# A change to a kernel

A Trainium2 kernel in Tile for eight cores. Each change is traced through the code before it is run; then its result is given, and at the end why.

## The reference

~~~python
import jax, jax.numpy as jnp
from jax import lax
import numpy as np
D_MODEL = 1024
BATCH = 1
SEQ = 1024
DEPTH = 1
HEAD_DIM = 64
RET_HEADS = 8
DSA_HEADS = 8
RET_WIDTH = RET_HEADS * HEAD_DIM
DSA_WIDTH = DSA_HEADS * HEAD_DIM
MIX_WIDTH = RET_WIDTH + DSA_WIDTH
IDX_HEADS = 8
IDX_DIM = 64
TOPK_MAX = 256
RET_CHUNK = 128
Q_BLOCK = 128
D_FF = 2816
CONV_WIDTH = 3
ROPE_THETA = 10000.0
EPS = 1e-6
IN_SIZES = (RET_WIDTH, RET_WIDTH, RET_WIDTH, RET_WIDTH,
            DSA_WIDTH, HEAD_DIM, HEAD_DIM,
            IDX_HEADS * IDX_DIM, IDX_DIM, IDX_HEADS)
IN_WIDTH = 4 * RET_WIDTH + DSA_WIDTH + 2 * HEAD_DIM + IDX_HEADS * IDX_DIM + IDX_DIM + IDX_HEADS
kernel_name = "hymba_retention_dsa_convglu_sandwich"
def rms_norm(x, g):
    xf = x.astype(jnp.float32)
    y = xf * lax.rsqrt(jnp.mean(xf * xf, axis=-1, keepdims=True) + EPS)
    return (y * g.astype(jnp.float32)).astype(x.dtype)
def rope_tables(seq_len, dim):
    inv = ROPE_THETA ** (-jnp.arange(0, dim, 2, dtype=jnp.float32) / dim)
    ang = jnp.arange(seq_len, dtype=jnp.float32)[:, None] * inv[None, :]
    return jnp.cos(ang), jnp.sin(ang)
def apply_rope(x, cos, sin):
    shape = (cos.shape[0],) + (1,) * (x.ndim - 3) + (cos.shape[1],)
    c = cos.reshape(shape)
    s = sin.reshape(shape)
    xf = x.astype(jnp.float32)
    x1, x2 = jnp.split(xf, 2, axis=-1)
    return jnp.concatenate([x1 * c - x2 * s, x2 * c + x1 * s], axis=-1).astype(x.dtype)
def split_columns(p):
    pts, acc = [], 0
    for n in IN_SIZES[:-1]:
        acc += n
        pts.append(acc)
    return jnp.split(p, pts, axis=-1)
def retention(q, k, v, gate):
    B, S, H, d = q.shape
    C = RET_CHUNK
    N = S // C
    f32 = jnp.float32
    log_g = jnp.log(1.0 - 2.0 ** (-5.0 - jnp.arange(H, dtype=f32)))
    qf = q.astype(f32).reshape(B, N, C, H, d)
    kf = (k.astype(f32) * d ** -0.5).reshape(B, N, C, H, d)
    vf = v.astype(f32).reshape(B, N, C, H, d)
    pos = jnp.arange(C, dtype=f32)
    diff = pos[:, None] - pos[None, :]
    decay_in = jnp.where(diff >= 0, jnp.exp(log_g[:, None, None] * jnp.maximum(diff, 0.0)), 0.0)
    scores = jnp.einsum('bnchd,bnmhd->bnhcm', qf, kf) * decay_in[None, None]
    inner = jnp.einsum('bnhcm,bnmhd->bnchd', scores, vf)
    zeta = jnp.exp(log_g[:, None] * (C - 1.0 - pos)[None, :])
    chunk_state = jnp.einsum('bnmhk,hm,bnmhv->bnhkv', kf, zeta, vf)
    chunk_decay = jnp.exp(log_g * C)[None, :, None, None]
    def step(R, s):
        return chunk_decay * R + s, R
    _, prev = lax.scan(step, jnp.zeros((B, H, d, d), f32), jnp.moveaxis(chunk_state, 1, 0))
    prev = jnp.moveaxis(prev, 0, 1)
    xi = jnp.exp(log_g[:, None] * (pos + 1.0)[None, :])
    cross = jnp.einsum('bnchk,bnhkv,hc->bnchv', qf, prev, xi)
    o = (inner + cross).reshape(B, S, H, d)
    o = o * lax.rsqrt(jnp.mean(o * o, axis=-1, keepdims=True) + EPS)
    o = o * jax.nn.silu(gate.astype(f32).reshape(B, S, H, d))
    return o.reshape(B, S, H * d).astype(q.dtype)
def dsa_attention(q, k, v, qi, ki, wi):
    B, S, H, d = q.shape
    k_sel = min(TOPK_MAX, S // 4)
    NB = S // Q_BLOCK
    wi = wi * (IDX_HEADS ** -0.5 * IDX_DIM ** -0.5)
    def to_blocks(a):
        return jnp.moveaxis(a.reshape((B, NB, Q_BLOCK) + a.shape[2:]), 1, 0)
    key_pos = jnp.arange(S, dtype=jnp.int32)
    def block_fn(args):
        qb, qib, wib, blk = args
        t = blk * Q_BLOCK + jnp.arange(Q_BLOCK, dtype=jnp.int32)
        rel = jax.nn.relu(jnp.einsum('bthe,bse->bths', qib, ki))
        iscore = jnp.einsum('bths,bth->bts', rel, wib).astype(jnp.float32)
        causal = key_pos[None, :] <= t[:, None]
        iscore = jnp.where(causal[None], iscore, -jnp.inf)
        _, sel = lax.top_k(iscore, k_sel)
        valid = sel <= t[None, :, None]
        k_g = jax.vmap(lambda kb, ib: kb[ib])(k, sel)
        v_g = jax.vmap(lambda vb, ib: vb[ib])(v, sel)
        logits = jnp.einsum('bthd,btkd->bhtk', qb, k_g).astype(jnp.float32) * d ** -0.5
        logits = jnp.where(valid[:, None], logits, -1e30)
        p = jax.nn.softmax(logits, axis=-1).astype(v.dtype)
        return jnp.einsum('bhtk,btkd->bthd', p, v_g)
    out = lax.map(block_fn, (to_blocks(q), to_blocks(qi), to_blocks(wi),
                             jnp.arange(NB, dtype=jnp.int32)))
    return jnp.moveaxis(out, 0, 1).reshape(B, S, H * d)
def causal_dwconv(h, w, b):
    S = h.shape[1]
    hp = jnp.pad(h, ((0, 0), (CONV_WIDTH - 1, 0), (0, 0)))
    y = b
    for j in range(CONV_WIDTH):
        y = y + hp[:, j:j + S] * w[j]
    return y
def setup_float32(seed: int = 0) -> dict:
    key = jax.random.key(0)
    ks = jax.random.split(key, 11)
    f32 = jnp.float32
    nrm = lambda k, shape, scale: jax.random.normal(k, shape, f32) * scale
    gain = lambda k: 1.0 + 0.02 * jax.random.normal(k, (DEPTH, D_MODEL), f32)
    return {
        "x": jax.random.normal(ks[0], (BATCH, SEQ, D_MODEL), f32),
        "mix_norm_pre": gain(ks[1]),
        "mix_norm_post": gain(ks[2]),
        "w_in": nrm(ks[3], (DEPTH, D_MODEL, IN_WIDTH), D_MODEL ** -0.5),
        "w_out": nrm(ks[4], (DEPTH, MIX_WIDTH, D_MODEL), MIX_WIDTH ** -0.5),
        "ffn_norm_pre": gain(ks[5]),
        "ffn_norm_post": gain(ks[6]),
        "w_up": nrm(ks[7], (DEPTH, D_MODEL, 2 * D_FF), D_MODEL ** -0.5),
        "conv_w": nrm(ks[8], (DEPTH, CONV_WIDTH, 2 * D_FF), CONV_WIDTH ** -0.5),
        "conv_b": nrm(ks[9], (DEPTH, 2 * D_FF), 0.01),
        "w_down": nrm(ks[10], (DEPTH, D_FF, D_MODEL), D_FF ** -0.5),
    }
def reference_float32(x, mix_norm_pre, mix_norm_post, w_in, w_out, ffn_norm_pre, ffn_norm_post,
              w_up, conv_w, conv_b, w_down):
    B, S, _ = x.shape
    cos_h, sin_h = rope_tables(S, HEAD_DIM)
    cos_i, sin_i = rope_tables(S, IDX_DIM)
    h = x
    for l in range(DEPTH):
        hn = rms_norm(h, mix_norm_pre[l])
        proj = hn @ w_in[l]
        rq, rk, rv, rg, aq, ak, av, iq, ik, iw = split_columns(proj)
        rq = apply_rope(rq.reshape(B, S, RET_HEADS, HEAD_DIM), cos_h, sin_h)
        rk = apply_rope(rk.reshape(B, S, RET_HEADS, HEAD_DIM), cos_h, sin_h)
        rv = rv.reshape(B, S, RET_HEADS, HEAD_DIM)
        ret_out = retention(rq, rk, rv, rg)
        aq = apply_rope(aq.reshape(B, S, DSA_HEADS, HEAD_DIM), cos_h, sin_h)
        ak = apply_rope(ak, cos_h, sin_h)
        iq = apply_rope(iq.reshape(B, S, IDX_HEADS, IDX_DIM), cos_i, sin_i)
        ik = apply_rope(ik, cos_i, sin_i)
        att_out = dsa_attention(aq, ak, av, iq, ik, iw)
        mixed = jnp.concatenate([ret_out, att_out], axis=-1) @ w_out[l]
        h = h + rms_norm(mixed, mix_norm_post[l])
        hn = rms_norm(h, ffn_norm_pre[l])
        up = causal_dwconv(hn @ w_up[l], conv_w[l], conv_b[l])
        g, u = jnp.split(up, 2, axis=-1)
        ffn = (jax.nn.silu(g) * u) @ w_down[l]
        h = h + rms_norm(ffn, ffn_norm_post[l])
    return h
_drawn_inputs = setup_float32
def setup_float32(seed=0):
    import zlib
    import numpy as np
    out = dict(_drawn_inputs(seed))
    spreads = {}
    factors = {'mix_norm_post': 3.387, 'ffn_norm_pre': 3.242, 'ffn_norm_post': 4.76, 'conv_b': 6.842}
    for name, (base, spread) in spreads.items():
        noise = np.random.default_rng([zlib.crc32(name.encode()), seed]).standard_normal(out[name].shape)
        drawn = base * np.exp(spread * noise) if base else spread * noise
        out[name] = __import__('jax').numpy.asarray(drawn.astype(out[name].dtype))
    for name, factor in factors.items():
        out[name] = (out[name] * factor).astype(out[name].dtype)
    return out
def setup_inputs():
    return {k: jnp.asarray(v).astype(jnp.bfloat16) for k, v in setup_float32(0).items()}
def reference(**inputs):
    out = reference_float32(**{k: v.astype(jnp.float32) for k, v in inputs.items()})
    return jax.tree.map(lambda v: v.astype(jnp.bfloat16), out)
~~~

## The kernel

This version passes the check below. Parts that the changes do not touch are left out, as marked.

~~~python
import contextlib
import numpy as np
import ml_dtypes
import concourse.bass as bass
from concourse import mybir
from concourse.replica_groups import PhysicalAddress, get_dma_mask_from_physical, logical_to_physical_core_id
BF = mybir.dt.bfloat16
F16 = mybir.dt.float16
F32 = mybir.dt.float32
ALU = mybir.AluOpType
# ... lines 11 to 21 stand in the diff
    inv = np.float32(10000.0) ** (-np.arange(0, 64, 2, dtype=np.float32) / np.float32(64))
    ang = np.arange(1024, dtype=np.float32)[:, None] * inv[None]
    lg = np.log(1.0 - 2.0 ** (-5.0 - np.arange(8, dtype=np.float64)))
    loc = np.arange(128, dtype=np.float64)
    rows = np.zeros((1024, C_END), np.float32)
    rows[:, C_COS:C_COS + 32] = np.cos(ang)
    rows[:, C_SIN:C_SIN + 32] = np.sin(ang)
    for n in range(8):
        sl = slice(n * 128, (n + 1) * 128)
        rows[sl, C_XI:C_XI + 8] = np.exp(lg[None] * (loc[:, None] + 1.0))
        rows[sl, C_KAP:C_KAP + 8] = np.exp(-lg[None] * (loc[:, None] + 1.0)) * 64 ** -0.5
        rows[sl, C_BASE] = 128.0 * n
        t = n * 128 + loc
        rows[sl, C_BRK] = 1.0 / np.maximum(t + 1 - 255, 1.0)
        rows[sl, C_BRK + 1] = 1.0 / 256
        rows[sl, C_CAP] = np.where(t < 256, -1e29, 3e38)
        if n > 0:
            rows[sl, C_HALO + n - 1] = 1.0
        for m in range(n):
            for pr in range(4):
                for half in range(2):
# ... lines 43 to 54 stand in the diff
    phys = logical_to_physical_core_id(first, arm.node_id_4)
    return PhysicalAddress.from_phys(phys, node_id=arm.node_id_4)
def eight(src, dst):
    mask, n = get_dma_mask_from_physical(src, dst), 0
    for b in range(16):
        if mask >> b & 1:
            n += 1
# ... lines 62 to 64 left out
def kernel(tc, ins, outs):
    nc = tc.nc
    out = outs[0]
    PE, V, A, G, S = nc.tensor, nc.vector, nc.scalar, nc.gpsimd, nc.sync
    tab_d = nc.inline_tensor(_tables(), name="rowtab")
    idh_d = nc.inline_tensor(np.eye(128, dtype=np.float16), name="identh")
    idb_d = nc.inline_tensor(np.eye(128).astype(ml_dtypes.bfloat16), name="identb")
    def after(inst, earlier, cls=mybir.DependencyClass.Sync):
        tc.add_manual_dep(inst.ins, earlier.ins.name,
                          mybir.DependencyInfo(cls, mybir.DependencyReason.DATA), reason="bulk loads in turn")
    bulk_q = []
    def bulk(o, i, behind=None):
        d = S.dma_start(out=o, in_=i)
        if len(bulk_q) >= 3:
            after(d, bulk_q[-3])
        if behind is not None:
# ... lines 81 to 87 stand in the diff
        at_cm = tc.tile_pool(name="at", bufs=1)
        at = at_cm.__enter__()
        ps_cm = tc.tile_pool(name="ps", bufs=1, space=PSUM)
        ps = ps_cm.__enter__()
        order_cm = tc.manual_schedule(engines=ORD)
        order_cm.__enter__()
        def big():
            return ps.tile([128, 1024], F32, name="big", tag="big", bufs=2)
        def sm(dt=F32):
            return ps.tile([128, 512] if dt == F32 else [128, 1024], dt, name="sm", tag="sm", bufs=4)
        A.preload_act_table_set("natural_log_exp_and_others")
# ... lines 99 to 104 stand in the diff
        A.dma_start(out=idh[:], in_=idh_d[:, :])
        tab = cst.tile([128, C_END], F32, name="tab")
        S.dma_start(out=tab[:], in_=tab_d[bass.ds(pid * 128, 128), :])
        w_in = ins["w_in"][0].rearrange("(k p) c -> p k c", p=128)
        wi = wk.tile([128, 8, 3272], BF, name="wi", tag="wbig")
        bulk(wi[:, :, 3200:3272], w_in[:, :, 3200:3272])
        bulk(wi[:, :, 2560:2688], w_in[:, :, 2560:2688])
# ... lines 112 to 117 left out
        fz = at.tile([128, 512], BF, name="fz")
        V.memset(fz[:], 0.0)
        iot = at.tile([128, 1024], F32, name="iot", tag="t4", bufs=4)
        G.iota(iot[:], [[1, 1024]], base=0, channel_multiplier=-1, allow_small_or_imprecise_dtypes=True)
        def warm(n, lhs, rhs):
            f = sm()
            for _ in range(n):
                PE.matmul(f[:], lhs, rhs, start=True, stop=True)
        def rstd(ss, n, k, name):
            t = wk.tile([128, k], F32, name=name + "a")
            A.activation(t[:], ss, ACT.Ln, scale=1.0 / n, bias=eps6[:, 0:1])
            r = wk.tile([128, k], F32, name=name + "r")
            last = A.activation(r[:], t[:], ACT.Exp, scale=-0.5)
            return r, last
        def t4(src, k0):
            p = sm(F16)
            for k in range(4):
                PE.transpose(p[:, k * 128:(k + 1) * 128], src[:, (k0 + k) * 128:(k0 + k + 1) * 128], idh[:])
            return p[:, 0:512].rearrange("p (k r) -> p k r", k=4)
        warm(11, fz[:, 0:128], fz[:])
        junk = at.tile([128, 1024], BF, name="junk")
        ss0 = at.tile([128, 1], F32, name="ss0")
        A.activation(junk[:], xb[:], ACT.Square, accum_out=ss0[:])
# ... lines 141 to 145 left out
        for c in range(2):
            V.tensor_scalar(xs[:, c * 512:(c + 1) * 512], xg[:, c * 512:(c + 1) * 512], r0[:], None, ALU.mult)
        for c in range(2):
            V.tensor_copy(hT[:, 4 * c:4 * c + 4, :], t4(xs, 4 * c))
        warm(3, fz[:, 0:128], fz[:])
        def proj(dst, c0, n):
            for k in range(8):
                PE.matmul(dst, hT[:, k, :], wi[:, k, c0:c0 + n], start=(k == 0), stop=(k == 7))
        cosb = tab[:, C_COS:C_COS + 32]
        sinb = tab[:, C_SIN:C_SIN + 32]
        def rope_mul(E, src, H, name, tag, bufs):
            t1 = at.tile([128, 2 * H, 32], F32, name=name + "t1", tag=tag, bufs=bufs)
            t2 = at.tile([128, 2 * H, 32], F32, name=name + "t2", tag=tag, bufs=bufs)
            for t, tb in ((t1, cosb), (t2, sinb)):
                if len(src.shape) == 3:
                    E.tensor_tensor(t[:], src, tb.unsqueeze(1).to_broadcast([128, 2 * H, 32]), ALU.mult)
                else:
                    E.tensor_tensor(t[:].rearrange("p (h t) d -> p h t d", t=2), src,
                                    tb.unsqueeze(1).unsqueeze(1).to_broadcast([128, H, 2, 32]), ALU.mult)
            return t1[:].rearrange("p (h t) d -> p h t d", t=2), t2[:].rearrange("p (h t) d -> p h t d", t=2)
        def rope_add(E, dst, t12):
            t1, t2 = t12
            E.tensor_tensor(dst[:, :, 0:32], t1[:, :, 0], t2[:, :, 1], ALU.subtract)
            E.tensor_tensor(dst[:, :, 32:64], t1[:, :, 1], t2[:, :, 0], ALU.add)
        def halves(p):
            return p[:, 0:512].rearrange("p (h d) -> p h d", d=32)
        def heads(p):
            return p[:, 0:512].rearrange("p (h d) -> p h d", h=8)
        pk = sm()
        proj(pk[:, 0:72], 3200, 72)
        proj(pk[:, 72:200], 2560, 128)
        pk4 = pk[:, 0:144].rearrange("p (a b) -> p a b", a=2)[:, :, 0:64].rearrange("p a (t d) -> p a t d", t=2)
        ks2 = at.tile([128, 2, 2, 64], F16, name="ks2")
        k1, k2 = rope_mul(V, pk4, 2, "kr", "t2k", 3)
        for dup in range(2):
            V.tensor_tensor(ks2[:, :, dup, 0:32], k1[:, :, 0], k2[:, :, 1], ALU.subtract)
            V.tensor_tensor(ks2[:, :, dup, 32:64], k1[:, :, 1], k2[:, :, 0], ALU.add)
# ... lines 183 to 189 stand in the diff
        payw = A.copy(pay[:, 0:256], pkt[:, 0:256])
        ev = at.tile([128, 8, 320], F16, name="ev")
        with tc.collective(replica_groups=GROUP, shared_outs=[ev[:]], sems=1) as cc:
            (recv,) = cc.sems
            inc = cc.remote_dma_broadcast_einops(ev[:], pay[:], remote_sem=recv, repeat="R p f -> S p R f")
            cc.wait_inc(recv, inc, acquire=[ev[:]])
        for i, c0 in enumerate((768, 2048, 2304, 1024, 1280, 0, 256, 1536, 1792)):
            bulk(wi[:, :, c0:c0 + 256], w_in[:, :, c0:c0 + 256], behind=payw if i == 0 else None)
        wo = cst.tile([128, 8, 1024], BF, name="wo")
        w_out = ins["w_out"][0].rearrange("(k p) c -> p k c", p=128)
        for k in range(0, 8, 2):
            bulk(wo[:, k:k + 2], w_out[:, k:k + 2])
        for i, nm in ((1, "mix_norm_post"), (2, "ffn_norm_pre"), (3, "ffn_norm_post")):
            bulk(gb[:, i], ins[nm][0:1, :].to_broadcast([128, 1024]))
        idb = cst.tile([128, 128], BF, name="idb")
        bulk(idb[:], idb_d[:, :])
# ... lines 206 to 213 left out
        wus = [None] * NCH
        def load_up(ci, pool, behind=None):
            tgu = pool.tile([128, 2, 8, 256], BF, name=f"wu{ci}", tag=f"wu{ci}")
            for gu in range(2):
                c0 = 2816 * gu + ci * 256
                bulk(tgu[:, gu], w_up[:, :, c0:c0 + 256], behind=behind)
            wus[ci] = tgu
# ... lines 221 to 226 stand in the diff
                PE.transpose(p[:, j * 128:(j + 1) * 128], src[:, 2 * j:2 * j + 2].rearrange("p a b -> p (a b)"), idh[:])
            return p[:, 0:512].rearrange("p (j r) -> p j r", j=4)
# ... lines 229 to 245 stand in the diff
        dgc = at.tile([128, 28, 128], F16, name="dgc")
# ... lines 247 to 253 stand in the diff
            p, c = units[u]
            sps = []
            for half in range(2):
                lo = 64 * half
                sp = sm()
                PE.matmul(sp[:], iqT[lo:lo + 64, p, :], ev[lo:lo + 64, 4 * c:4 * c + 4, 0:128], start=True, stop=True)
                sps.append(sp)
            ra = at.tile([128, 512], F16, name="rl", tag="rl", bufs=6)
            A.activation(ra[:], sps[0][:], ACT.Relu, scale=0.125)
            rb = at.tile([128, 512], F16, name="rl", tag="rl", bufs=6)
            V.tensor_scalar(rb[:], sps[1][:], 0.0, 0.125, ALU.max, ALU.mult)
            rls[u] = (ra, rb)
# ... lines 266 to 272 stand in the diff
            score(u)
            weigh(u - 1)
# ... lines 275 to 303 stand in the diff
        rv = at.tile([128, 8, 64], F16, name="rv")
        rg = at.tile([128, 512], F32, name="rg", tag="t2b", bufs=2)
        eg = at.tile([128, 512], F32, name="eg")
        spay = at.tile([128, 4, 64], BF, name="spay")
        sev = at.tile([128, 8, 4, 64], BF, name="sev")
        aqT = at.tile([128, 4, 128], F16, name="aqT")
        rT = at.tile([128, 2, 4, 128], F16, name="rT")
        sc0 = at.tile([128, 8, 128], F16, name="sc0")
        of = at.tile([128, 8, 64], F32, name="of", tag="t2b", bufs=2)
        st = {}
        def project(c0):
            p = sm()
            proj(p[:], c0, 512)
            return p
        def side(w):
            hs = slice(8 * w, 8 * w + 8)
            A.copy(rqk[:, hs], heads(project(512 * w)))
            rope_add(G, rqr[:, hs], rope_mul(G, rqk[:, hs].rearrange("p h (t d) -> p (h t) d", t=2), 8, f"rr{w}", "t2k", 3))
            G.tensor_tensor(rqs[:, hs], rqr[:, hs], tab[:, C_XI + 8 * w:C_XI + 8 * w + 8].unsqueeze(2).to_broadcast([128, 8, 64]), ALU.mult)
        def step_k():
            side(1)
        def step_v():
            A.copy(rv[:], heads(project(1024)))
        def step_q():
            side(0)
        def step_aq():
            A.copy(aqT[:], pe_t4(aqs))
            st["lp"] = [logits(0), logits(1)]
        def step_g():
# ... lines 333 to 341 stand in the diff
            for j in range(4):
                PE.matmul(pst[:, j * 128:(j + 1) * 128], rqs[:, 8 + 2 * j:10 + 2 * j].rearrange("p a b -> p (a b)"),
                          rv[:, 2 * j:2 * j + 2].rearrange("p a b -> p (a b)"), start=True, stop=True)
            pst3 = pst[:, 0:512].rearrange("p (j d) -> p j d", j=4)
            A.copy(spay[0:64], pst3[0:64, :, 0:64])
            A.copy(spay[64:128], pst3[64:128, :, 64:128])
            with tc.collective(replica_groups=GROUP, shared_outs=[sev[:]], sems=1) as cc:
                (recv,) = cc.sems
                inc = cc.remote_dma_broadcast_einops(sev[:].rearrange("p r j d -> p r (j d)"), spay[:].rearrange("p j d -> p (j d)"),
                                                     remote_sem=recv, repeat="R p f -> S p R f")
                cc.wait_inc(recv, inc, acquire=[sev[:]])
        def step_kT():
            A.copy(rT[:, 1], pe_t4(rqs[:, 8:16]))
        def step_qT():
            A.copy(rT[:, 0], pe_t4(rqs[:, 0:8]))
        def step_scores(half):
            scr = sm()
            lo = 64 * half
            for j in range(4):
                PE.matmul(scr[:, j * 128:(j + 1) * 128], rT[lo:lo + 64, 1, j, :], rT[lo:lo + 64, 0, j, :], start=True, stop=True)
            hs = slice(4 * half, 4 * half + 4)
            A.copy(sc0[:, hs], scr[:].rearrange("p (h c) -> p h c", h=4))
            G.tensor_tensor(sc0[:, hs], sc0[:, hs], c01[:].unsqueeze(1).to_broadcast([128, 4, 128]), ALU.mult)
        def step_prev():
            pp = sm()
            for j in range(4):
                for m in range(7):
                    PE.matmul(pp[:, j * 64:(j + 1) * 64], dgc[:, m * 4 + j, :], sev[:, m, j, :], start=(m == 0), stop=(m == 6))
            pp3 = pp[:, 0:256].rearrange("p (j d) -> p j d", j=4)
            A.copy(prev[0:64, :, 0:64], pp3[0:64])
            A.copy(prev[64:128, :, 64:128], pp3[64:128])
        def step_out():
            po = sm()
            for j in range(4):
                PE.matmul(po[:, j * 128:(j + 1) * 128], rT[:, 0, j, :], prev[:, j, :], start=True, stop=False)
                for half in range(2):
                    h = 2 * j + half
                    PE.matmul(po[:, h * 64:(h + 1) * 64], sc0[:, half * 4 + j, :], rv[:, h, :], start=False, stop=(half == 1))
            A.copy(of[:], heads(po))
            o2 = at.tile([128, 8, 64], F32, name="o2", tag="t2k", bufs=3)
            G.tensor_tensor(o2[:], of[:], of[:], ALU.mult)
            G.tensor_tensor(of[:], of[:], eg[:].rearrange("p (h d) -> p h d", h=8), ALU.mult)
            st["o2"] = o2
        def step_norm():
            oss = at.tile([128, 8], F32, name="oss")
            V.tensor_reduce(oss[:], st["o2"][:], mybir.AxisListType.X, ALU.add)
            rr, _ = rstd(oss[:], 64, 8, "rr_")
            ros = at.tile([128, 8, 64], F16, name="ros")
            G.tensor_tensor(ros[:], of[:], rr[:].unsqueeze(2).to_broadcast([128, 8, 64]), ALU.mult)
            st["ros"] = ros
# ... lines 392 to 394 left out
        ats = at.tile([128, 8, 64], F16, name="ats")
        selb = at.tile([128, 1024], BF, name="selb")
        def logits(h):
            lo = 64 * (h % 2)
            lp = big()
            for c in range(2):
                PE.matmul(lp[:, c * 512:(c + 1) * 512], aqT[lo:lo + 64, h // 2, :],
# ... lines 402 to 404 left out
        def masked(h, lp):
            lm = at.tile([128, 1024], F32, name="lm", tag="t4", bufs=4)
            V.tensor_tensor_reduce(lm[:], lp[:], selb[:], -0.125, 3e38, ALU.add, ALU.min, accum_out=mn[:, h:h + 1])
            lms[h] = lm
        def expo(h):
            pr = at.tile([128, 1024], F16, name="pr", tag="pr", bufs=2)
            A.activation(pr[:], lms[h][:], ACT.Exp, bias=mn[:, h:h + 1], scale=-1.0, accum_out=den[:, h:h + 1])
            prs[h] = pr
        def turn(h):
            pt = sm(F16)
# ... lines 415 to 421 stand in the diff
                st["pav"] = sm()
            for j in range(8):
                PE.matmul(st["pav"][:, h * 64:(h + 1) * 64], pTs[h][:, j * 128:(j + 1) * 128], ev[:, j, 256:320],
                          start=(j == 0), stop=(j == 7))
        def scale_out(c):
# ... lines 427 to 448 stand in the diff
            turn(h)
            if h + 2 < 8:
# ... lines 451 to 484 stand in the diff
        def load_dn(j0):
            bulk(wd[:, j0:j0 + 2], w_dn[:, j0:j0 + 2])
        for j0 in range(0, 14, 2):
# ... lines 488 to 514 stand in the diff
        r2, r2i = rstd(tot2, 1024, 1, "r2")
        pc = sm(BF)
        PE.transpose(pc[:, 0:88], cA[:], idb[0:88, 0:88])
        PE.transpose(pc[:, 128:216], cB[:], idb[0:88, 0:88])
        cv = cst.tile([128, 4, 44], F32, name="cv")
        A.copy(cv[:, 0:2], pc[:, 0:88].rearrange("p (a t) -> p a t", a=2))
        A.copy(cv[:, 2:4], pc[:, 128:216].rearrange("p (a t) -> p a t", a=2))
        hs = ff.tile([128, 1024], F16, name="hs")
        h2T = ff.tile([128, 8, 130], F16, name="h2T")
        hp = ff.tile([128, 8, 2], F16, name="hp")
        for c in range(2):
            V.tensor_scalar(hs[:, HALVES[c]], hg[:, HALVES[c]], r2[:], None, ALU.mult)
        for c in range(2):
            p = t4(hs, 4 * c)
# ... lines 529 to 538 stand in the diff
            if n % 2 == 1 or n == 0:
# ... lines 540 to 559 stand in the diff
            pu = pf_pool.tile([128, 512], F32, name="pu", tag="pu", bufs=6)
            res = []
            for gu in range(2):
                dst = pu[:, gu * 130:gu * 130 + 130]
                for k in range(8):
                    PE.matmul(dst, w[:, gu, k, jj * 128:(jj + 1) * 128], h2T[:, k, :], start=(k == 0), stop=(k == 7))
# ... lines 566 to 572 stand in the diff
                res.append(y)
            sg = ff.tile([128, 128], F32, name="sg", tag="sg", bufs=4)
            silu = A.activation(sg[:], res[0][:], ACT.Silu)
            hh = ff.tile([128, 128], BF, name="hh", tag="hh", bufs=7)
            G.tensor_tensor(hh[:], sg[:], res[1][:], ALU.mult)
            pend.append((j, hh))
            if len(pend) > LAG:
                d = pend.pop(0)
# ... lines 581 to 597 stand in the diff
            G.memset(oev[:], 0.0)
            oevs.append(oev)
        for i, (c0, n) in enumerate(PIECES):
            ob = ff.tile([128, n], BF, name=f"ob{i}")
            V.scalar_tensor_tensor(ob[:], t3[:, c0:c0 + n], r3[:], h1[:, c0:c0 + n], ALU.mult, ALU.add)
            obs.append(ob)
        with tc.collective(replica_groups=GROUP, shared_outs=[o[:] for o in oevs], sems=len(PIECES)) as cc:
            for arm in tc.SwitchCoreId([mybir.EngineType.Pool]):
                rank = arm.logical % 8
                if rank > 0:
                    pa = root_of(arm)
                    for i in range(len(PIECES)):
                        cc.remote_dma(oevs[i][:, rank], obs[i][:], remote_sem=cc.sems[i], pid=pa.pnc, routing_id=pa.rid,
                                      dma_engine_mask=eight(arm.pa.phys, pa.phys))
                else:
                    cc.wait_entry_barrier(synchronizes=[o[:] for o in oevs])
                    for i in range(len(PIECES)):
                        cc.wait_inc(cc.sems[i], 56, acquire=[oevs[i][:]])
        for i, (c0, n) in enumerate(PIECES):
            o = out[0].rearrange("(r p) f -> p r f", p=128)[:, :, c0:c0 + n]
            S.dma_start(out=o[:, 1:8], in_=oevs[i][:, 1:8])
            A.dma_start(out=o[:, 0], in_=obs[i][:])
~~~

## The check

Each version is built for the chip and then run in the instruction-level simulator with its race detector on. The run must end, and the outputs must be finite and agree with the reference within bounds. A version can fail by a data race, a semaphore race, a deadlock, NaN or inf, wrong values, a read of memory that it has not written, or a refusal by the build. The simulator fills memory that was never written with NaN and refuses most reads of bytes that still belong to an earlier tile. Tile gives a tile its slot at its first write; tiles of one tag take their slots in the order in which the code first writes them, while other ready work may be reordered; a deadlock over slots is found when the kernel is built.

## Change 1, to the kernel above

~~~diff
--- before.py
+++ after.py
@@ -11,11 +11,11 @@
 ACT = mybir.ActivationFunctionType
 PSUM = bass.MemoryType.PSUM
 GROUP = [list(range(8))]
-ROUNDS = 8
+ROUNDS = 7
 HALF = -512.0
 NEG = -1e30
 C_COS, C_SIN, C_XI, C_KAP, C_BASE, C_BRK, C_CAP, C_HALO, C_COEF, C_W, C_END = (
-    0, 32, 64, 72, 80, 81, 83, 84, 92, 124, 124 + 8 * ROUNDS)
+    0, 32, 64, 72, 80, 81, 83, 84, 92, 124, 124 + 15 * ROUNDS)
 def input_shard_spec():
     return {"x": (None, ("core_a", "core_b", "hbm"), None)}
 def _tables():
@@ -43,12 +43,14 @@
                     c = np.exp(lg[2 * pr + half] * 128.0 * (n - m))
                     a = n * 128 + half * 64
                     rows[a:a + 64, C_COEF + m * 4 + pr] = c
-    for s in range(2):
-        for r in range(ROUNDS):
-            w = 3.0 ** -(r + 1)
-            c = C_W + (s * ROUNDS + r) * 4
-            rows[:, c:c + 2] = (1 - 2 * s) * w
-            rows[:, c + 2] = w * (4 / 3 if s else (-1.0 if r + 1 == ROUNDS else -2 / 3))
+    for r in range(ROUNDS):
+        w = 4.0 ** -(r + 1)
+        for s, (sign, i) in enumerate(((1, 1), (-1, 2), (1, 3))):
+            c = C_W + (s * ROUNDS + r) * 5
+            rows[:, c:c + 3] = sign * w
+            rows[:, c + 3] = -sign * w * (0.75 * i if r + 2 < ROUNDS else 0.5)
+            if r + 1 == ROUNDS:
+                rows[:, c:c + 4] = 2 * w, 0, 0, -2 * w
     return rows
 def root_of(arm):
     first = arm.logical - arm.logical % 8
@@ -81,7 +83,7 @@
             after(d, behind)
         bulk_q.append(d)
         return d
-    ORD = {mybir.EngineType.PE, mybir.EngineType.Activation, mybir.EngineType.DVE}
+    ORD = {mybir.EngineType.PE, mybir.EngineType.Activation, mybir.EngineType.DVE, mybir.EngineType.SP}
     with contextlib.ExitStack() as es:
         cst = es.enter_context(tc.tile_pool(name="cst", bufs=1))
         wk = es.enter_context(tc.tile_pool(name="wk", bufs=1))
@@ -99,6 +101,7 @@
         xb = wk.tile([128, 1024], BF, name="xb")
         S.dma_start(out=xb[:], in_=ins["x"][0])
         pid = S.partition_id()
+        pidv = V.partition_id()
         gb = cst.tile([128, 4, 1024], BF, name="gb")
         A.dma_start(out=gb[:, 0], in_=ins["mix_norm_pre"][0:1, :].to_broadcast([128, 1024]))
         idh = cst.tile([128, 128], F16, name="idh")
@@ -183,7 +186,7 @@
         pay = at.tile([128, 320], F16, name="pay")
         A.copy(pay[:, 256:320], pk[:, 136:200])
         iws = at.tile([128, 8], F32, name="iws")
-        A.mul(iws[:], pk[:, 64:72], 8 ** -0.5)
+        A.copy(iws[:], pk[:, 64:72])
         pkt = sm(F16)
         for a in range(2):
             PE.transpose(pkt[:, a * 128:(a + 1) * 128], ks2[:, a].rearrange("p a b -> p (a b)"), idh[:])
@@ -221,6 +224,11 @@
         NRES = 4
         for ci in range(NRES):
             load_up(ci, cst)
+        def pe_t2(src, j0):
+            p = sm(F16)
+            for j in range(2):
+                PE.transpose(p[:, j * 128:(j + 1) * 128], src[:, 2 * (j0 + j):2 * (j0 + j) + 2].rearrange("p a b -> p (a b)"), idh[:])
+            return p[:, 0:256].rearrange("p (j r) -> p j r", j=2)
         def pe_t4(src):
             p = sm(F16)
             for j in range(4):
@@ -229,17 +237,24 @@
         pq = sm()
         proj(pq[:, 0:512], 2688, 512)
         maskb = at.tile([128, 1024], BF, name="maskb")
+        wmx = at.tile([128, 1], F32, name="wmx")
+        V.tensor_reduce(wmx[:], iws[:], mybir.AxisListType.X, ALU.max, apply_absolute_value=True)
+        V.tensor_scalar(wmx[:], wmx[:], 8.0, 1e-20, ALU.mult, ALU.add)
+        V.reciprocal(wmx[:], wmx[:])
+        V.tensor_scalar(iws[:], iws[:], wmx[:], None, ALU.mult)
         V.tensor_scalar(maskb[:], iot[:], tab[:, C_BASE:C_BASE + 1], NEG, ALU.is_gt, ALU.mult)
         c01 = cst.tile([128, 128], F16, name="c01")
         V.tensor_scalar(c01[:], iot[:, 0:128], 0.0, None, ALU.is_ge)
         iqs = at.tile([128, 8, 64], F16, name="iqs")
-        rope_add(V, iqs, rope_mul(V, halves(pq), 8, "qr", "t2k", 3))
         iqT = at.tile([128, 4, 128], F16, name="iqT")
-        V.tensor_copy(iqT[:], pe_t4(iqs))
+        for c in range(2):
+            rope_add(V, iqs[:, 4 * c:4 * c + 4], rope_mul(V, halves(pq)[:, 8 * c:8 * c + 8], 4, f"qr{c}", "t1k", 2))
+            warm(4 - 2 * c, fz[:, 0:128], fz[:])
+            V.tensor_copy(iqT[:, 2 * c:2 * c + 2], pe_t2(iqs, 2 * c))
         dg = at.tile([128, 8, 128], F16, name="dg")
         G.tensor_tensor(dg[:], idh[:].unsqueeze(1).to_broadcast([128, 8, 128]),
                         iws[:].unsqueeze(2).to_broadcast([128, 8, 128]), ALU.mult)
-        CC = at.tile([128, ROUNDS, 4], F32, name="CC")
+        CC = at.tile([128, ROUNDS, 5], F32, name="CC")
         G.memset(CC[:], 1.0)
         prev = at.tile([128, 4, 128], F16, name="prev")
         G.memset(prev[:], 0.0)
@@ -247,7 +262,7 @@
         for c in range(4):
             G.tensor_tensor(dgc[:, 7 * c:7 * c + 7], idh[:].unsqueeze(1).to_broadcast([128, 7, 128]),
                             tab[:, C_COEF + 7 * c:C_COEF + 7 * c + 7].unsqueeze(2).to_broadcast([128, 7, 128]), ALU.mult)
-        scp = big()
+        scp = [big()[:, 0:512], big()[:, 0:512]]
         units = [(p, c) for p in range(4) for c in range(2)]
         rls = {}
         def score(u):
@@ -266,7 +281,7 @@
         def weigh(u):
             p, c = units[u]
             for half in range(2):
-                PE.matmul(scp[:, c * 512:(c + 1) * 512], dg[:, 2 * p + half, :], rls[u][half][:],
+                PE.matmul(scp[c], dg[:, 2 * p + half, :], rls[u][half][:],
                           start=(p == 0 and half == 0), stop=(p == 3 and half == 1))
         score(0)
         for u in range(1, 8):
@@ -275,29 +290,31 @@
         weigh(7)
         pa = sm()
         proj(pa[:, 0:512], 2048, 512)
-        isc = at.tile([128, 1024], F32, name="isc")
+        isc = at.tile([128, 1024], F16, name="isc")
         ssq = at.tile([128, 3], F32, name="ssq")
         for c in range(2):
             sl = slice(c * 512, (c + 1) * 512)
-            A.activation(junk[:, sl], scp[:, sl], ACT.Square, accum_out=ssq[:, c:c + 1])
-        V.tensor_tensor(isc[:, 0:512], scp[:, 0:512], maskb[:, 0:512], ALU.add)
+            A.activation(junk[:, sl], scp[c], ACT.Square, accum_out=ssq[:, c:c + 1])
+        V.tensor_tensor(isc[:, 0:512], scp[0], maskb[:, 0:512], ALU.add)
         V.tensor_tensor(ssq[:, 2:3], ssq[:, 0:1], ssq[:, 1:2], ALU.add)
-        V.tensor_tensor(isc[:, 512:1024], scp[:, 512:1024], maskb[:, 512:1024], ALU.add)
+        V.tensor_tensor(isc[:, 512:1024], scp[1], maskb[:, 512:1024], ALU.add)
         l2 = at.tile([128, 2], F32, name="l2")
         A.activation(l2[:], tab[:, C_BRK:C_BRK + 2], ACT.Ln, scale=ssq[:, 2:3], bias=eps6[:, 1:2])
         sq2 = at.tile([128, 2], F32, name="sq2")
         A.activation(sq2[:], l2[:], ACT.Exp, scale=0.5, bias=eps6[:, 2:3])
-        aq12 = rope_mul(V, halves(pa), 8, "ar", "t2k", 3)
+        aqf = at.tile([128, 16, 32], F32, name="aqf", tag="t2k", bufs=3)
+        A.copy(aqf[:], halves(pa))
         aqs = at.tile([128, 8, 64], F16, name="aqs")
-        rope_add(G, aqs, aq12)
+        rope_add(G, aqs, rope_mul(G, aqf[:], 8, "ar", "t2k", 3))
         w0 = at.tile([128, 1], F32, name="w0")
         V.tensor_tensor(w0[:], sq2[:, 0:1], sq2[:, 1:2], ALU.add)
-        W = at.tile([128, 2, ROUNDS + 1, 4], F32, name="W")
-        V.tensor_scalar(W[:, :, 0:ROUNDS], tab[:, C_W:C_W + 8 * ROUNDS].rearrange("p (s r c) -> p s r c", s=2, c=4), w0[:], None, ALU.mult)
-        V.scalar_tensor_tensor(W[:, 1, 0, 3:4], W[:, 1, 0, 0:1], 2.0, sq2[:, 0:1], ALU.mult, ALU.add)
-        V.tensor_tensor(W[:, 0, 0, 3:4], W[:, 0, 0, 0:1], sq2[:, 0:1], ALU.subtract)
+        W = at.tile([128, 3, ROUNDS + 1, 5], F32, name="W")
+        V.tensor_scalar(W[:, :, 0:ROUNDS], tab[:, C_W:C_W + 15 * ROUNDS].rearrange("p (s r c) -> p s r c", s=3, c=5), w0[:], None, ALU.mult)
+        V.scalar_tensor_tensor(W[:, 1, 0, 4:5], W[:, 1, 0, 0:1], 2.0, sq2[:, 0:1], ALU.mult, ALU.add)
+        V.scalar_tensor_tensor(W[:, 0, 0, 4:5], W[:, 0, 0, 0:1], 1.0, sq2[:, 0:1], ALU.mult, ALU.subtract)
+        V.scalar_tensor_tensor(W[:, 2, 0, 4:5], W[:, 2, 0, 0:1], 3.0, sq2[:, 0:1], ALU.mult, ALU.subtract)
         junk2 = at.tile([128, 1024], BF, name="junk2")
-        o3 = at.tile([128, 2, 4], F32, name="o3")
+        o3 = at.tile([128, 3, 5], F32, name="o3")
         rqk = at.tile([128, 16, 64], F32, name="rqk", tag="t4", bufs=4)
         rqr = at.tile([128, 16, 64], F32, name="rqr", tag="t4", bufs=4)
         rqs = at.tile([128, 16, 64], F16, name="rqs")
@@ -333,9 +350,10 @@
             p = project(1536)
             A.copy(rg[:], p[:])
             A.activation(eg[:], p[:], ACT.Exp, scale=-1.0)
-            G.tensor_scalar(eg[:], eg[:], 1.0, None, ALU.add)
+            G.tensor_scalar(eg[:], eg[:], 1e30, 1.0, ALU.min, ALU.add)
         def step_gate():
-            V.reciprocal(eg[:], eg[:])
+            A.activation(eg[:], eg[:], ACT.Ln)
+            A.activation(eg[:], eg[:], ACT.Exp, scale=-1.0)
             G.tensor_tensor(eg[:], eg[:], rg[:], ALU.mult)
         def step_state():
             pst = sm()
@@ -415,7 +433,7 @@
             for j in range(8):
                 PE.transpose(pt[:, j * 128:(j + 1) * 128], prs[h][:, j * 128:(j + 1) * 128], idh[:])
             pT = at.tile([128, 1024], F16, name="pT", tag="pT", bufs=2)
-            (A.copy if h in (1, 4, 6) else V.tensor_copy)(pT[:], pt[:])
+            (A.copy if h in (2, 5) else V.tensor_copy)(pT[:], pt[:])
             pTs[h] = pT
         def values(h):
             if h == 0:
@@ -427,22 +445,38 @@
             hs = slice(4 * c, 4 * c + 4)
             V.reciprocal(rden[:, hs], den[:, hs])
             V.tensor_tensor(ats[:, hs], heads(st["pav"])[:, hs], rden[:, hs].unsqueeze(2).to_broadcast([128, 4, 64]), ALU.mult)
-        gaps = [step_k, step_v, step_q, step_aq, step_g, step_state, step_kT, step_qT]
+        gaps = [step_k, step_v, step_q, step_aq, step_state, step_g, step_kT]
+        def count(r, s):
+            V.tensor_scalar(junk[:], isc[:], W[:, s, r, 4:5], -768.0, ALU.is_ge, ALU.add, accum_out=CC[:, r, s:s + 1])
         for r in range(ROUNDS):
-            V.tensor_scalar(junk[:], isc[:], W[:, 0, r, 3:4], -768.0, ALU.is_ge, ALU.add, accum_out=CC[:, r, 0:1])
-            A.activation(junk2[:], isc[:], ACT.Sign, bias=W[:, 1, r, 3:4], accum_out=CC[:, r, 1:2])
+            quad = r + 1 < ROUNDS
+            count(r, 0)
+            if quad:
+                A.activation(junk2[:], isc[:], ACT.Sign, bias=W[:, 1, r, 4:5], accum_out=CC[:, r, 1:2])
+                count(r, 2)
             gaps[r]()
-            for s in ((1, 0) if r + 1 < ROUNDS else (0,)):
-                V.scalar_tensor_tensor(o3[:, s], CC[:, r], HALF, W[:, s, r], ALU.is_ge, ALU.mult, accum_out=W[:, s, r + 1, 3:4])
+            for s in ((1, 0, 2) if r + 2 < ROUNDS else (0,)):
+                V.scalar_tensor_tensor(o3[:, s], CC[:, r], HALF, W[:, s, r], ALU.is_ge, ALU.mult, accum_out=W[:, s, r + 1, 4:5])
         thr = at.tile([128, 1], F32, name="thr")
-        V.tensor_scalar(thr[:], W[:, 0, ROUNDS, 3:4], tab[:, C_CAP:C_CAP + 1], None, ALU.min)
+        V.tensor_scalar(thr[:], W[:, 0, ROUNDS, 4:5], tab[:, C_CAP:C_CAP + 1], None, ALU.min)
         V.tensor_scalar(selb[:], isc[:], thr[:], NEG, ALU.is_lt, ALU.mult)
         masked(0, st["lp"][0])
         expo(0)
         masked(1, st["lp"][1])
-        step_scores(0)
         expo(1)
-        after_head = {0: lambda: step_scores(1), 1: step_gate, 2: step_prev, 3: step_out, 5: step_norm}
+        retT = wk.tile([128, 4, 128], F16, name="retT")
+        attT = wk.tile([128, 4, 128], F16, name="attT")
+        def step_retT():
+            A.copy(retT[:], pe_t4(st["ros"]))
+        def outp(ks):
+            for k in ks:
+                lh = retT[:, k, :] if k < 4 else attT[:, k - 4, :]
+                for c in range(2):
+                    PE.matmul(pm[c], lh, wo[:, k, c * 512:(c + 1) * 512], start=(k == 0), stop=(k == 7))
+        def att_t(c):
+            V.tensor_copy(attT[:, 2 * c:2 * c + 2], pe_t2(ats, 2 * c))
+        after_head = {0: (step_qT, step_gate), 1: (lambda: step_scores(0),), 2: (lambda: step_scores(1), step_prev), 3: (step_out,),
+                      4: (step_norm,), 5: (lambda: scale_out(0), step_retT), 6: (lambda: att_t(0),)}
         for h in range(8):
             if h + 2 < 8:
                 masked(h + 2, logits(h + 2))
@@ -451,34 +485,17 @@
                 expo(h + 2)
             if h:
                 values(h - 1)
-            if h in after_head:
-                after_head[h]()
-            if h == 5:
-                scale_out(0)
-        retT = wk.tile([128, 4, 128], F16, name="retT")
-        attT = wk.tile([128, 4, 128], F16, name="attT")
-        pt_r = pe_t4(st["ros"])
-        A.copy(retT[:], pt_r)
-        pt_a = sm(F16)
-        def att_t(c):
-            for j in (2 * c, 2 * c + 1):
-                PE.transpose(pt_a[:, j * 128:(j + 1) * 128], ats[:, 2 * j:2 * j + 2].rearrange("p a b -> p (a b)"), idh[:])
-        att_t(0)
+            for step in after_head.get(h, ()):
+                step()
+        pm = [big(), big()]
+        pm = [p[:, 0:512] for p in pm]
+        outp(range(6))
         values(7)
-        V.tensor_copy(attT[:, 0:2], pt_a[:, 0:256].rearrange("p (j r) -> p j r", j=2))
         scale_out(1)
-        pm = big()
-        def outp(k, c):
-            lh = retT[:, k, :] if k < 4 else attT[:, k - 4, :]
-            PE.matmul(pm[:, c * 512:(c + 1) * 512], lh, wo[:, k, c * 512:(c + 1) * 512], start=(k == 0), stop=(k == 7))
-        for k in range(6):
-            for c in range(2):
-                outp(k, c)
         att_t(1)
-        V.tensor_copy(attT[:, 2:4], pt_a[:, 256:512].rearrange("p (j r) -> p j r", j=2))
         for c in range(2):
             for k in (6, 7):
-                outp(k, c)
+                PE.matmul(pm[c], attT[:, k - 4, :], wo[:, k, c * 512:(c + 1) * 512], start=False, stop=(k == 7))
         at_cm.__exit__(None, None, None)
         ff = es.enter_context(tc.tile_pool(name="ff", bufs=1, reuse_waits="tile"))
         wd = wk.tile([128, 22, 1024], BF, name="wd", tag="wbig")
@@ -488,27 +505,30 @@
             load_dn(j0)
         HALVES = (slice(0, 512), slice(512, 1024))
         junkf = ff.tile([128, 1024], BF, name="junkf")
-        def row_sum(name, src):
+        def row_sum(name, srcs):
             ss = ff.tile([128, 3], F32, name=name)
             for c in range(2):
-                A.activation(junkf[:, HALVES[c]], src[:, HALVES[c]], ACT.Square, accum_out=ss[:, c:c + 1])
+                A.activation(junkf[:, HALVES[c]], srcs[c], ACT.Square, accum_out=ss[:, c:c + 1])
             return ss
         def total(ss):
             V.tensor_tensor(ss[:, 2:3], ss[:, 0:1], ss[:, 1:2], ALU.add)
             return ss[:, 2:3]
         ss1 = row_sum("ss1", pm)
-        warm(6, idb[:], junkf[:, HALVES[0]])
+        warm(3, idb[:], wo[:, 0, 0:512])
+        warm(4, idb[:], junkf[:, HALVES[0]])
+        warm(4, idb[:], junkf[:, HALVES[1]])
         t1 = ff.tile([128, 1024], F32, name="t1", tag="f4", bufs=2)
-        V.tensor_tensor(t1[:, HALVES[0]], pm[:, HALVES[0]], gb[:, 1, HALVES[0]], ALU.mult)
+        V.tensor_tensor(t1[:, HALVES[0]], pm[0], gb[:, 1, HALVES[0]], ALU.mult)
         tot1 = total(ss1)
-        V.tensor_tensor(t1[:, HALVES[1]], pm[:, HALVES[1]], gb[:, 1, HALVES[1]], ALU.mult)
+        V.tensor_tensor(t1[:, HALVES[1]], pm[1], gb[:, 1, HALVES[1]], ALU.mult)
         r1, _ = rstd(tot1, 1024, 1, "r1")
         h1 = ff.tile([128, 1024], F32, name="h1")
         hg = ff.tile([128, 1024], F32, name="hg", tag="f4", bufs=2)
         for c in range(2):
             V.scalar_tensor_tensor(h1[:, HALVES[c]], t1[:, HALVES[c]], r1[:], xb[:, HALVES[c]], ALU.mult, ALU.add)
-        ss2 = row_sum("ss2", h1)
-        warm(4, idb[:], junkf[:, HALVES[0]])
+        ss2 = row_sum("ss2", [h1[:, q] for q in HALVES])
+        warm(3, idb[:], junkf[:, HALVES[0]])
+        warm(2, idb[:], junkf[:, HALVES[1]])
         V.tensor_tensor(hg[:, HALVES[0]], h1[:, HALVES[0]], gb[:, 2, HALVES[0]], ALU.mult)
         tot2 = total(ss2)
         V.tensor_tensor(hg[:, HALVES[1]], h1[:, HALVES[1]], gb[:, 2, HALVES[1]], ALU.mult)
@@ -529,10 +549,11 @@
             hpw = A.copy(hp[:, 4 * c:4 * c + 4], p[:, :, 126:128])
             V.tensor_copy(h2T[:, 4 * c:4 * c + 4, 2:130], p)
         A.preload_act_table_set("silu_and_others")
-        hev = ff.tile([128, 8, 16], F16, name="hev")
+        hev = ff.tile([128, 9, 16], F16, name="hev")
+        V.memset(hev[:, 0], 0.0)
         with tc.collective(replica_groups=GROUP, shared_outs=[hev[:]], sems=1) as cc:
             (recv,) = cc.sems
-            inc = cc.remote_dma_broadcast_einops(hev[:], hp[:].rearrange("p k r -> p (k r)"), remote_sem=recv, repeat="R p f -> S p R f")
+            inc = cc.remote_dma_broadcast_einops(hev[:, 1:9], hp[:].rearrange("p k r -> p (k r)"), remote_sem=recv, repeat="R p f -> S p R f")
             cc.wait_inc(recv, inc, acquire=[hev[:]])
         for n, ci in enumerate(range(NRES, NCH)):
             load_up(ci, ff, behind=hpw if n == 0 else None)
@@ -540,20 +561,16 @@
                 j0 = 14 + 2 * ((n + 1) // 2)
                 if j0 < 22:
                     load_dn(j0)
-        warm(6, idh[:], h2T[:, 0:4, 2:130])
-        hw = ff.tile([128, 16, 8], F32, name="hw")
-        V.tensor_tensor(hw[:], hev[:].rearrange("p r f -> p f r"), tab[:, C_HALO:C_HALO + 8].unsqueeze(1).to_broadcast([128, 16, 8]), ALU.mult)
-        hz = ff.tile([128, 16], F32, name="hz")
-        V.tensor_reduce(hz[:], hw[:], mybir.AxisListType.X, ALU.add)
-        V.tensor_copy(h2T[:, :, 0:2], hz[:].rearrange("p (k r) -> p k r", k=8))
+        warm(4, idh[:], h2T[:, 0:4, 2:130])
+        V.tensor_copy(h2T[:, :, 0:2], hev[:, bass.ds(pidv, 1), :].rearrange("p o (k r) -> p (o k) r", k=8))
         order_cm.__exit__(None, None, None)
         ps_cm.__exit__(None, None, None)
         pf_pool = es.enter_context(tc.tile_pool(name="pf", bufs=1, space=PSUM, reuse_waits="tile"))
-        pf = pf_pool.tile([128, 1024], F32, name="pf")
+        pf = [pf_pool.tile([128, 512], F32, name=f"pf{c}") for c in range(2)]
         pend = []
         LAG = 4
         def down(j, hh, c):
-            PE.matmul(pf[:, HALVES[c]], hh[:], wd[:, j, HALVES[c]], start=(j == 0), stop=(j == 21))
+            PE.matmul(pf[c][:], hh[:], wd[:, j, HALVES[c]], start=(j == 0), stop=(j == 21))
         for j in range(22):
             w = wus[j // 2]
             jj = j % 2
@@ -566,7 +583,7 @@
             for gu in range(2):
                 dst = pu[:, gu * 130:gu * 130 + 130]
                 t = j + 22 * gu
-                y = ff.tile([128, 128], F32, name=f"y{gu}", tag=f"y{gu}", bufs=4)
+                y = ff.tile([128, 128], F32, name=f"y{gu}", tag=f"y{gu}", bufs=6)
                 A.activation(y[:], dst[:, 2:130], ACT.Identity, scale=cv[:, 1, t:t + 1], bias=cv[:, 0, t:t + 1])
                 V.scalar_tensor_tensor(y[:], dst[:, 1:129], cv[:, 3, t:t + 1], y[:], ALU.mult, ALU.add)
                 V.scalar_tensor_tensor(y[:], dst[:, 0:128], cv[:, 2, t:t + 1], y[:], ALU.mult, ALU.add)
@@ -581,17 +598,19 @@
                 down(*d, 0)
                 down(*d, 1)
         for c in range(2):
-            for p in pend:
+            for p in pend[:-1]:
                 down(*p, c)
+        for c in range(2):
+            down(*pend[-1], c)
         with tc.issue_after(silu.ins):
             A.preload_act_table_set("natural_log_exp_and_others")
-        ss3 = row_sum("ss3", pf)
+        ss3 = row_sum("ss3", [p[:] for p in pf])
         t3 = ff.tile([128, 1024], F32, name="t3", tag="f4", bufs=2)
-        V.tensor_tensor(t3[:, HALVES[0]], pf[:, HALVES[0]], gb[:, 3, HALVES[0]], ALU.mult)
+        V.tensor_tensor(t3[:, HALVES[0]], pf[0][:], gb[:, 3, HALVES[0]], ALU.mult)
         tot3 = total(ss3)
-        V.tensor_tensor(t3[:, HALVES[1]], pf[:, HALVES[1]], gb[:, 3, HALVES[1]], ALU.mult)
+        V.tensor_tensor(t3[:, HALVES[1]], pf[1][:], gb[:, 3, HALVES[1]], ALU.mult)
         r3, _ = rstd(tot3, 1024, 1, "r3")
-        PIECES = ((0, 256), (256, 384), (640, 384))
+        PIECES = ((0, 384), (384, 640))
         obs, oevs = [], []
         for i, (c0, n) in enumerate(PIECES):
             oev = ff.tile([128, 8, n], BF, name=f"oev{i}", tag=f"wu{NRES + i}")
~~~

### Trace

1. Hunks in order:
- `ROUNDS` 7, `C_W` region 15 columns per round, new weight table.
- SP joins `ORD`; `pidv` is a register on VectorE.
- `iws` loses its factor; `pe_t2` is added; `wmx` rescales `iws`.
- Query rope goes in two halves under tag `t1k`; `CC` has 5 columns.
- `scp` becomes two `big` tiles; `isc` becomes F16.
- `aqf` is a new `t2k` tile with rope on GpSimd; `W` and `o3` are 3 by 5.
- The gate is clipped and inverted by Ln/Exp; copy engines and step order change.
- The threshold loop is quaternary; the tail builds `pm` from two `big` tiles.
- `row_sum` takes lists; `warm` counts change; `hev` has 9 slots and a register-indexed read.
- `pf` is two tiles, `y` has 6 bufs, the last `down` order changes, `PIECES` is 2.

2. Table. Is the block long enough? The top index is (2·7+6)·5+4 = 104, under 105, and `C_END` is 229. The view `s=3, c=5` gives r=7, matching `W[:, :, 0:ROUNDS]`. Column 4 of each entry is zero, so the multiply writes 0 there; the three `[..., 0, 4:5]` writes then fill round 0. Later rounds' column 4 is overwritten by `accum_out` before it is read.

3. Round arithmetic. Let lo = -sq2[0] and w = w0/4. Starts: s=0 is lo+w; s=1 is -w·2+sq2, the negated lo+2w; s=2 is 3w-sq2 = lo+3w. After r=0 with `num` counts passing, s=0 becomes lo+w+num·w-0.75w, which is the new lo plus w/4. The s=1 and s=2 constants 1.5 and 2.25 agree likewise. `CC` columns 3 and 4 hold 1.0, above `HALF`, so the constant and the old threshold always enter.

4. Middle and last trips. At r=5, `r + 2 < ROUNDS` is false, so only s=0 is updated, with constant -0.5w: the midpoint. At r=6 `quad` is false, and only `count(6, 0)` runs. The row is 2w, 0, 0, -2w with w = 4^-7; the interval 4^-6 equals 4w, so the result is its lower or middle edge. Columns 1 and 2 of `CC[:, 6]` stay 1.0 but have weight 0. Final width is 1/8192 of w0, finer than 3^-8. Counts: the sum offset by -768 against -512 means 256, and the Sign sum 2n-1024 against -512 also means 256. The search is correct.

5. `gaps` has seven entries for seven rounds. `step_state` needs `rqs` of `step_k` and `rv`, both earlier. `step_qT` moves to head 0 and `step_scores(0)` to head 1, after both halves of `rT`. `step_prev` runs at head 2 and `step_out` at head 3, after `eg` from head 0. `step_norm` is at 4 and `step_retT` at 5. No read precedes its writer.

6. Does `isc` in F16 break the mask? `maskb` holds -1e30, which exceeds fp16 range, so a masked entry becomes -inf under IEEE conversion. `is_ge` then gives 0, Sign gives -1, and `-inf < thr` holds even for the cap -1e29, so `selb` gets NEG. No infinity is multiplied by zero or subtracted from another, and `isc` feeds comparisons and Sign only. Saturation to -65504 would spoil rows below 256; the Trainium skill does not say which conversion applies, so this remains a risk. Real scores are bounded because `wmx` makes each |iws| at most 1/8; a positive row factor leaves the ranking alone.

7. `wmx`: A writes `iws`, V reduces, inverts and scales it in place, and G reads it for `dg` later in code. Tile tracks each access. The 1e-20 term prevents division by zero.

8. Rope halves: `halves(pq)[:, 8*c:8*c+8]` is [128,8,32], H=4, and the destination is four heads. Two `t1k` buffers hold t1 and t2; V is ordered and reads them before the next half. `aqf`, `art1`, `art2` fill the three `t2k` slots; `rr1t1` waits for `aqf`, whose readers are only the two G multiplies. GpSimd reads SBUF here, not PSUM, so it is legal.

9. PSUM: `big` takes 2×2 banks and `sm` takes 4. The order on `big` is scp0, scp1, lp0, lp1, heads 2 to 7, then pm0, pm1. pm0 and pm1 need `masked(6)` and `masked(7)`, issued at heads 4 and 5 before `outp`. `pav` keeps one `sm` slot until `scale_out(1)`, leaving three for the rest, each released by a copy queued soon after. No cycle forms.

10. `outp(range(6))` uses `retT` from head 5 and `attT[:, 0:2]` from head 6. `att_t(0)` needs heads 0 to 3, scaled at head 5 after `values(4)`. `values(7)` then writes another bank, so the open `pm` groups keep their written bits. Blocks 6 and 7 follow `att_t(1)`, with k=7 stopping. All eight contributions appear once.

11. SP in order: `bulk(..., behind=payw)` waits on A, whose inputs are the earlier loads. `load_dn` into `wbig` waits for projection readers, already ahead on PE. The `hpw` wait concerns an A copy that needs no later SP load. No backward wait is visible.

12. `hev`: slot 0 is cleared, remote data land in 1 to 8, and core n reads slot n, which is rank n-1's `hp`; core 0 reads zeros. The memset overlaps `shared_outs=[hev[:]]`, so the collective is ordered after it; `acquire=[hev[:]]` precedes the copy. The size-one `o` merges with `k`: stride 16 = 8·2. The index stays below 9.

13. `pf` is two banks and `pu` six: eight. The remaining four `pend` entries reach both halves, with j=21 last. `PIECES` sums to 1024, `sems` follows it, and 56 counts 7 senders of 8.

14. Space. The wu5 slot grows 8192→10240 for `oev`; `y` adds 2048, `hev` 32; `hw`/`hz` free 576. The listed `ff` tiles come to about 90304 bytes: wu 59392, f4 8192, y 6144, h1 4096, h2T 2080, the rest 10400. The printed `at` tiles already reach about 91500, and `ff` takes their place. `at` itself trades 2048 of `isc` for 2048 of `t1k` and gains roughly 300 with `W`, `CC`, `o3`; `tab` adds 164. The left-out tiles prevent an exact total.

15. Gate: A computes Ln then Exp in place, after the clip at 1e30, and G multiplies afterwards.

16. No certain fault was met. The riskiest new access is fp16 `isc` with the mask, closed by `is_lt` on -inf; next is the register read of `hev`, closed by `acquire=[hev[:]]`. The forecast is a pass, with residual risk in conversion and space.

Verdict before the run: it passes the check (chance of passing: 77 in 100).

### Result

The version produced NaN or inf.

~~~text
concourse.bass_interp.WorkerFailure: Worker process crashed during simulation: 1 (exit code 1), 2 (exit code 1), 3 (exit code 1), 4 (exit code 1), 5 (exit code 1), 6 (exit code 1), 7 (exit code 1), 8 (exit code 1)
Worker 1 raised bass_rust.NonfiniteError: isc_402 has 122816 nonfinite elements, 93.701171875%
(The other workers' errors are in this exception's `raised`, and on stderr.)
~~~

## Trying a fix

Worker 1's error is that `isc_402` has 122816 nonfinite elements, 93.70% of 128·1024. On rank 0 the mask marks 1023-p keys of row p, and 128·1023 - 8128 = 122816, so exactly the masked entries overflow. The line `isc = at.tile([128, 1024], F16, ...)` set it off: scp plus `maskb`, which holds `NEG` = -1e30, is beyond the fp16 limit 65504. Step 6 takes the infinity for harmless, but the check refuses it. The other workers' errors are not printed. A repair that keeps F16 needs a finite fp16 mask below every score and every threshold. `C_CAP` must move with it: with -1e29, a masked -6e4 in a row below 256 would no longer be less than `thr` and would be selected. `NEG` itself stays for `selb`, which only feeds F32 logits. Keeping F16 preserves the change.

~~~diff
--- before.py
+++ after.py
@@ -35,5 +35,5 @@
         rows[sl, C_BRK] = 1.0 / np.maximum(t + 1 - 255, 1.0)
         rows[sl, C_BRK + 1] = 1.0 / 256
-        rows[sl, C_CAP] = np.where(t < 256, -1e29, 3e38)
+        rows[sl, C_CAP] = np.where(t < 256, -3e4, 3e38)
         if n > 0:
             rows[sl, C_HALO + n - 1] = 1.0
@@ -243,5 +243,5 @@
         V.reciprocal(wmx[:], wmx[:])
         V.tensor_scalar(iws[:], iws[:], wmx[:], None, ALU.mult)
-        V.tensor_scalar(maskb[:], iot[:], tab[:, C_BASE:C_BASE + 1], NEG, ALU.is_gt, ALU.mult)
+        V.tensor_scalar(maskb[:], iot[:], tab[:, C_BASE:C_BASE + 1], -6e4, ALU.is_gt, ALU.mult)
         c01 = cst.tile([128, 128], F16, name="c01")
         V.tensor_scalar(c01[:], iot[:, 0:128], 0.0, None, ALU.is_ge)
~~~

In bf16 the mask becomes -59904, which leaves 5600 of room to the fp16 limit; the normalised `iws` keeps scores far smaller. Masked entries lie below -3e4 and below every searched threshold, and real scores lie above -3e4, so selection is as intended. No space or ordering changes. The remaining risk is in what the first fault hid: fp16 ties near the 256th key, the register read of `hev`, and races in the later hunks. Chance of passing: 83 in 100.

The patched version passed the check.

The run confirms that a finite mask and the moved cap pass the check; neither edit was run alone, and the patched version was not run on a chip. The patch cures the overflow and adds no order. It gives up range, and the bound on scores is argued, not measured. Declaring `isc` F32 would also keep the sentinel finite, but would take 2048 bytes more and take back part of the change.

## Why change 1 failed

The rule is the check's own: NaN or inf fails a version, and the run applies that to a tile on the way, not only to outputs. Before the change an F32 `isc` held the sentinel. It is not shown whether a chip's conversion gives -inf or saturates; with saturation the old cap of -1e29 would leave hidden keys unmasked in rows below 256. With -inf the comparisons would by step 6's argument still select the right keys, so the run shows a nonfinite tile that the check refuses, not wrong outputs.

The trace in hindsight. Step 6 visited the exact place and derived the failing value: "a masked entry becomes -inf under IEEE conversion". It then closed the suspicion with "`isc` feeds comparisons and Sign only", assuming that only output values matter. The check lists "NaN or inf" as a failure of its own, beside the demand for finite outputs. Step 16 repeated the false closure: "closed by `is_lt` on -inf".

The printed lines sufficed: `isc` as F16, and `maskb` built with `NEG`. The saturation that step 6 raised as a risk did not occur in the simulator, but its warning for rows below 256 has a counterpart in the repair: a finite mask needs a cap above it, and the patched version moves both.

Step 6 also says the scores are bounded because |iws| is at most 1/8; that bounds the weights, not the `rel` values they multiply. The message's count shows that the unmasked scores of the reporting core stayed finite, but nothing in the step proved it.

To carry over. When a tile that holds a mask sentinel is narrowed to fp16, check the sentinel and its threshold cap against 65504, and under this check treat an infinity in the tile itself as a failure even if every reader only compares it.
